# A change to a kernel

A Trainium2 kernel in Tile for eight cores. Each change is traced through the code before it is run; then its result is given, and at the end why.

## The inputs

From the reference program:

~~~python
D_MODEL = 2048
BATCH = 1
SEQ = 256
DEPTH = 2
N_EVEN = (DEPTH + 1) // 2
N_ODD = DEPTH // 2
BRANCH = D_MODEL
MIX_WIDTH = 2 * BRANCH
A_HEAD_DIM = 128
A_HEADS = BRANCH // A_HEAD_DIM
A_CHUNK = 32
B_GROUPS = 8
B_GROUP_DIM = BRANCH // B_GROUPS
C_CONV = 3
D_HEAD_DIM = 64
D_HEADS = BRANCH // D_HEAD_DIM
D_GROUPS = 4
D_HPG = D_HEADS // D_GROUPS
D_STATE = 128
D_CONV = 3
D_CHUNK = 64
D_XBC = BRANCH + 2 * D_GROUPS * D_STATE
EPS = 1e-6
EV_SIZES = (BRANCH, BRANCH, BRANCH, BRANCH, BRANCH, BRANCH, BRANCH)
OD_SIZES = (BRANCH, BRANCH, BRANCH, BRANCH, BRANCH, D_XBC, 2 * D_HEADS)
EV_COLS = sum(EV_SIZES)
OD_COLS = sum(OD_SIZES)
kernel_name = "hybrid_hgrn2_fnet_shortconv_ssd_encoder"
_drawn_inputs = setup_float32
def setup_float32(seed: int = 0) -> dict:
    key = jax.random.key(0)
    ks = jax.random.split(key, 18)
    f32 = jnp.float32
    nrm = lambda k, shape, s: jax.random.normal(k, shape, f32) * s
    dt_init = jnp.exp(jax.random.uniform(ks[14], (N_ODD, 2, D_HEADS), f32)
                      * (np.log(0.1) - np.log(0.001)) + np.log(0.001))
    return {
        "x": nrm(ks[0], (BATCH, SEQ, D_MODEL), 1.0),
        "norm_w": 1.0 + nrm(ks[1], (DEPTH, D_MODEL), 0.02),
        "final_norm_w": 1.0 + nrm(ks[2], (D_MODEL,), 0.02),
        "ev_w_in": nrm(ks[3], (N_EVEN, D_MODEL, EV_COLS), D_MODEL ** -0.5),
        "ev_w_out": nrm(ks[4], (N_EVEN, MIX_WIDTH, D_MODEL), MIX_WIDTH ** -0.5),
        "hgrn_lb_logits": nrm(ks[5], (DEPTH + 1, BRANCH), 0.1),
        "hgrn_norm_w": 1.0 + nrm(ks[6], (N_EVEN, BRANCH), 0.02),
        "fnet_w": nrm(ks[7], (N_EVEN, B_GROUPS, B_GROUP_DIM, B_GROUP_DIM), B_GROUP_DIM ** -0.5),
        "fnet_b": nrm(ks[8], (N_EVEN, BRANCH), 0.01),
        "od_w_in": nrm(ks[9], (N_ODD, D_MODEL, OD_COLS), D_MODEL ** -0.5),
        "od_w_out": nrm(ks[10], (N_ODD, MIX_WIDTH, D_MODEL), MIX_WIDTH ** -0.5),
        "sconv_w": nrm(ks[11], (N_ODD, C_CONV, BRANCH), C_CONV ** -0.5),
        "ssd_conv_w": nrm(ks[12], (N_ODD, D_CONV, D_XBC), D_CONV ** -0.5),
        "ssd_conv_b": nrm(ks[13], (N_ODD, D_XBC), 0.01),
        "ssd_dt_bias": dt_init + jnp.log(-jnp.expm1(-dt_init)),
        "ssd_a_log": jnp.log(jax.random.uniform(ks[15], (N_ODD, 2, D_HEADS), f32, 1.0, 16.0)),
        "ssd_d": 1.0 + nrm(ks[16], (N_ODD, D_HEADS), 0.1),
        "ssd_norm_w": 1.0 + nrm(ks[17], (N_ODD, BRANCH), 0.02),
    }
def setup_float32(seed=0):
    import zlib
    import numpy as np
    out = dict(_drawn_inputs(seed))
    spreads = {}
    factors = {'final_norm_w': 7.647,
     'hgrn_norm_w': 5.823,
     'fnet_b': 25.534,
     'ssd_conv_b': 7.334,
     'ssd_norm_w': 19.548}
    for name, (base, spread) in spreads.items():
        noise = np.random.default_rng([zlib.crc32(name.encode()), seed]).standard_normal(out[name].shape)
        drawn = base * np.exp(spread * noise) if base else spread * noise
        out[name] = __import__('jax').numpy.asarray(drawn.astype(out[name].dtype))
    for name, factor in factors.items():
        out[name] = (out[name] * factor).astype(out[name].dtype)
    return out
def setup_inputs():
    return {k: jnp.asarray(v).astype(jnp.bfloat16) for k, v in setup_float32(0).items()}
~~~

## The kernel

This version passes the check below. Parts that the changes do not touch are left out, as marked.

~~~python
from collections import deque
import numpy as np
import ml_dtypes
import concourse.bass as bass
import concourse.tile as tile
from concourse import mybir
F32 = mybir.dt.float32
BF = mybir.dt.bfloat16
U16 = mybir.dt.uint16
ALU = mybir.AluOpType
ACT = mybir.ActivationFunctionType
AX = mybir.AxisListType
ET = mybir.EngineType
P = 128
T = 256
D = 2048
# ... lines 17 to 37 left out
def kernel(tc, ins, outs):
# ... lines 39 to 41 left out
    with (
        tc.sbuf_pool(name="w", bufs=1) as wp,
        tc.sbuf_pool(name="a", bufs=1) as ap,
        tc.sbuf_pool(name="rot", bufs=2) as rp,
        tc.psum_pool(name="pin", bufs=3) as pin,
        tc.psum_pool(name="pm", bufs=3) as pm,
        tc.psum_pool(name="po", bufs=2) as po,
        tc.manual_schedule(engines={ET.PE, ET.Activation, ET.DVE, ET.Pool, ET.SP}),
    ):
        _body(tc, nc, ins, outs, pid, d_dft, wp, ap, rp, pin, pm, po)
def _body(tc, nc, ins, outs, pid, d_dft, wp, ap, rp, pin, pm, po):
    V, S, G, PE = nc.vector, nc.scalar, nc.gpsimd, nc.tensor
    grp = pid // 2
    par = pid % 2
    SYNC = mybir.DependencyInfo(mybir.DependencyClass.Sync, mybir.DependencyReason.DATA)
    def tl(name, shape, dt, tag=None):
        return ap.tile(shape, dt, name=name, tag="t_" + (tag or name))
    xin = ins["x"][0]
    w1 = ins["ev_w_in"][0].rearrange("(k p) c -> p k c", p=P)
    w2 = ins["od_w_in"][0].rearrange("(k p) c -> p k c", p=P)
# ... lines 62 to 73 stand in the diff
        return wp.tile([P, nk, n], BF, name=name, tag=tag or name)
    def wload(t, src, col, pieces=4):
        st = t.shape[1] // pieces
        return [wdma(t[:, i * st:(i + 1) * st, 0:256], src[:, i * st:(i + 1) * st, bass.ds(col, 256)]) for i in range(pieces)]
    xt = tl("xt", [P, 2, D], BF)
    xv = xin.rearrange("(t p) c -> p t c", p=P)
# ... lines 80 to 82 left out
    W = {nm: wtile("w_" + nm, 16, 264 if nm == "q" else 256) for nm in names}
    sec = {"q": 0, "v": 1, "ff": 2, "fb": 3, "g": 4, "u": 5, "bg": 6}
    def wpiece(nm, i, n=8):
        wdma(W[nm][:, i * n:(i + 1) * n, 0:256], w1[:, i * n:(i + 1) * n, bass.ds(pid * 256 + sec[nm] * 2048, 256)])
    nc.sync.dma_start(out=prow_a[:], in_=ins["norm_w"][0].rearrange("(k p) -> k p", p=P))
    for j in range(5):
        if j < 4:
# ... lines 90 to 96 stand in the diff
    for nm in ("q", "u"):
        for i in range(2):
            wpiece(nm, i)
    dft = tl("dft", [P, 1024], BF)
    wdma(dft[:], d_dft[:])
    fw = tl("fw", [P, 2, 256], BF)
    wdma(fw[:], ins["fnet_w"][0, 0].rearrange("(k p) d -> p k d", p=P))
# ... lines 104 to 108 left out
    wob = wtile("wob", 16, 256)
    woa = wtile("woa", 16, 256)
    wload(wob, wo1[:, 16:32, :], pid * 256, 2)
    wload(woa, wo1[:, 0:16, :], pid * 256)
    W2 = {}
    wdt64 = wtile("wdt64", 16, 64)
# ... lines 115 to 120 stand in the diff
            wdma(W2["z"][:, n0:n0 + 4, 0:256], w2p[:, e, 4 * i:4 * i + 4, bass.ds(pid * 256 + 4 * 2048, 256)])
    wbc = wtile("w_BC", 16, 128, "w_fb")
    held_bc = None
    for e in range(2):
        d = wdma(wbc[:, 8 * e:8 * e + 8, :], w2p[:, e, :, bass.ds(par * 512 + grp * 128 + 6 * 2048, 128)])
        held_bc = held_bc or d
    held = []
    for nm, s, tg in (("xs", 5, "ff"), ("cc", 2, "u"), ("ci", 0, "v"), ("cg", 3, "bg"), ("cb", 1, "g")):
        W2[nm] = wtile("w_" + nm + "2", 16, 256, "w_" + tg)
        held += wload(W2[nm], w2, pid * 256 + s * 2048)
# ... lines 131 to 137 left out
    ident_t = tl("ident", [P, P], BF)
    ident = ident_t[:]
    trib = tl("trib", [P, 2, P], BF)
    G.affine_select(out=ident, in_=ones_b[:, 0:P], pattern=[[1, P]], base=0, channel_multiplier=-1, compare_op=ALU.is_equal, fill=0.0)
    G.dma_start(out=prow[6:8, :], in_=ins["norm_w"][1][bass.ds(pid * 256, 256)].rearrange("(t c) -> t c", c=P))
    G.dma_start(out=prow[8:10, :], in_=ins["hgrn_norm_w"][0].rearrange("(t c) -> t c", c=P))
    G.dma_start(out=prow[10:12, :], in_=ins["fnet_b"][0].rearrange("(t c) -> t c", c=P))
    G.dma_start(out=prow[12:18, :], in_=ins["sconv_w"][0].rearrange("a (t c) -> (a t) c", c=P))
    G.dma_start(out=prow[18:20, :], in_=ins["ssd_norm_w"][0].rearrange("(t c) -> t c", c=P))
    cw = tl("cw", [4, 384], BF)
    G.dma_start(out=cw[0:3, 0:256], in_=ins["ssd_conv_w"][0][:, bass.ds(pid * 256, 256)])
    G.dma_start(out=cw[3:4, 0:256], in_=ins["ssd_conv_b"][:, bass.ds(pid * 256, 256)])
    G.dma_start(out=cw[0:3, 256:384], in_=ins["ssd_conv_w"][0][:, bass.ds(par * 512 + grp * 128 + 2048, 128)])
    G.dma_start(out=cw[3:4, 256:384], in_=ins["ssd_conv_b"][:, bass.ds(par * 512 + grp * 128 + 2048, 128)])
    hv = tl("hv", [P, 20], BF)
    G.dma_start(out=hv[:, 0:8], in_=ins["ssd_dt_bias"][0].rearrange("d h -> (d h)").partition_broadcast(P))
    G.dma_start(out=hv[:, 8:16], in_=ins["ssd_a_log"][0].rearrange("d h -> (d h)").partition_broadcast(P))
    G.dma_start(out=hv[:, 16:20], in_=ins["ssd_d"][0].partition_broadcast(P))
    fnw = tl("fnw", [P, 256], BF)
    G.dma_start(out=fnw[:], in_=ins["final_norm_w"][:].partition_broadcast(P))
    G.affine_select(out=trib[:, 0, :], in_=ones_b[:, 0:P], pattern=[[1, P]], base=0, channel_multiplier=-1, compare_op=ALU.is_ge, fill=0.0)
    G.affine_select(out=trib[:, 1, :], in_=ones_b[:, 0:P], pattern=[[-1, P]], base=0, channel_multiplier=1, compare_op=ALU.is_ge, fill=0.0)
    trif, trirev = trib[:, 0, :], trib[:, 1, :]
# ... lines 161 to 170 left out
    G.memset(mhalf[:], -0.5)
    scd = tl("scd", [P, 2, 4, P], BF)
    G.memset(scd[:], 0.0)
    lgt = [tl("lg" + nm, [P, 2, T + 1], F32) for nm in "fb"]
    V.memset(lgt[1][:, :, 0:1], 0.0)
    identf = tl("identf", [P, P], F32)
    V.tensor_copy(out=identf[:], in_=ident)
    def proj_units(parts, rhs, ks, perm=False, split=True):
# ... lines 179 to 181 left out
        for gi, gk in enumerate(groups):
            for pi, (o, w, c0, m, b) in enumerate(parts):
                for n, (pos, k) in enumerate(gk):
                    def u(o=o, w=w, c0=c0, m=m, k=k, n=n, gi=gi, b=b, kk=(pos if perm else k)):
                        i = PE.matmul(o, lhsT=w[:, kk, c0:c0 + m], rhs=rhs(k), start=(b not in first),
                                      stop=(gi == len(groups) - 1 and n == len(gk) - 1), skip_group_check=True)
                        first.add(b)
                        return i
                    units.append(u)
        return units
    def run(units, n=None):
        n = len(units) if n is None else n
        r = None
        for _ in range(n):
            r = units.pop(0)()
        return r
    def pin_tile(shape=(P, 2, T), dt=F32, name="ps_in"):
        return pin.tile(list(shape), dt, tag="pin", name=name)
    def sec_units(w, rhs, ks, perm=False, split=False):
        ps = pin_tile()
        return ps, proj_units([(ps[:, ct, :], w, ct * P, P, 0) for ct in range(2)], rhs, ks, perm, split)
    def half_units(w, ct, rhs, ks):
        ps = pin_tile((P, T))
        return ps, proj_units([(ps[:], w, ct * P, P, 0)], rhs, ks, split=False)
    K16 = list(range(16))
    x1k = lambda k: xT[:, k, :]
    warm = pm.tile([P, T], F32, tag="pm", name="ps_warm")
    for i in range(15):
        PE.matmul(warm[:], lhsT=ones_b[:, 0:P], rhs=ones_b[:], start=True, stop=True)
    prm_a = tl("prm_a", [P, 16], F32)
    xT = tl("xT", [P, 16, T], BF)
# ... lines 213 to 215 left out
    ps = pm.tile([P, 16], BF, tag="pm", name="ps_pa")
    PE.transpose(ps[:], prow_a[:], ident[0:16, 0:16])
    V.tensor_copy(out=prm_a[:], in_=ps[:])
    ps_f = pin_tile()
    un_f = []
    for j in range(4):
        for ct in range(2):
            for k in range(4 * j, 4 * j + 4):
                def u(ct=ct, k=k):
                    PE.matmul(ps_f[:, ct, :], lhsT=W["ff"][:, k, ct * P:(ct + 1) * P], rhs=xT[:, k, :], start=(k == 0 and ct == 0), stop=(k == 15), skip_group_check=True)
                un_f.append(u)
    def squares(j):
        xs_ = xt[:, :, j * 512:(j + 1) * 512]
# ... lines 229 to 242 stand in the diff
    squares(3)
    ss1 = tl("ss1", [P, 2], F32)
    V.tensor_reduce(out=ss1[:], in_=ssq[:], axis=AX.X, op=ALU.add)
    def rstd_cols(name, ss, n=2):
        ms = tl(name + "_ms", [P, n], F32)
        G.tensor_scalar(out=ms[:], in0=ss, scalar1=1.0 / D, scalar2=EPS, op0=ALU.mult, op1=ALU.add)
        r = tl(name, [P, n], F32)
        G.tensor_tensor(out=r[:], in0=ms[:], in1=mhalf[:, 0:n], op=ALU.pow)
        return r
    def bcast_rows(name, cols):
        ps = pm.tile([P, T], F32, tag="pm", name=name + "_ps")
        for t in range(2):
            dg = rp.tile([P, P], F32, tag="dg", name=name + "_dg")
            V.tensor_scalar(out=dg[:], in0=identf[:], scalar1=cols[:, t:t + 1], scalar2=None, op0=ALU.mult)
            PE.matmul(ps[:, t * P:(t + 1) * P], lhsT=ones_f[:], rhs=dg[:], start=True, stop=True)
        r = tl(name, [P, T], F32)
        V.tensor_copy(out=r[:], in_=ps[:])
        return r
    def rb2x(rb):
        return rb[:].unsqueeze(1).to_broadcast([P, 2, T])
    rs1 = rstd_cols("rs1", ss1[:])
# ... lines 264 to 274 stand in the diff
    V.tensor_tensor(out=lm[:], in0=lg3[:, 0, :], in1=lg3[:, 1, :], op=ALU.max)
    V.tensor_tensor(out=lm[:], in0=lm[:], in1=lg3[:, 2, :], op=ALU.max)
    V.tensor_tensor(out=lt[:], in0=lg3, in1=lm[:].unsqueeze(1).to_broadcast([P, 3, 2]), op=ALU.subtract)
    S.activation(out=lt[:], in_=lt[:], func=ACT.Exp)
    lsum = tl("lsum", [P, 2], F32)
    V.tensor_tensor(out=lsum[:], in0=lt[:, 0, :], in1=lt[:, 1, :], op=ALU.add)
    V.tensor_tensor(out=lsum[:], in0=lsum[:], in1=lt[:, 2, :], op=ALU.add)
    V.reciprocal(out=lsum[:], in_=lsum[:])
    lb = tl("lb", [P, 2], F32)
    V.tensor_tensor(out=lb[:], in0=lt[:, 0, :], in1=lsum[:], op=ALU.mult)
# ... lines 285 to 287 left out
    V.tensor_scalar(out=Av[:], in0=lb[:], scalar1=0.5, scalar2=0.5, op0=ALU.mult, op1=ALU.add)
    V.tensor_scalar(out=Bv[:], in0=lb[:], scalar1=-0.5, scalar2=0.5, op0=ALU.mult, op1=ALU.add)
    V.tensor_scalar(out=nBv[:], in0=lb[:], scalar1=0.5, scalar2=-0.5, op0=ALU.mult, op1=ALU.add)
    def gate_a(ps, fwd):
        nm = "f" if fwd else "b"
        z = rp.tile([P, 2, T], F32, tag="z", name="z" + nm)
        V.tensor_tensor(out=z[:], in0=ps[:], in1=rb2x(rb1), op=ALU.mult)
        th = rp.tile([P, 2, T], F32, tag="th", name="th" + nm)
        S.activation(out=th[:], in_=z[:], func=ACT.Tanh, scale=0.5)
        key = tl("key" + nm, [P, 2, T], BF)
        for h in range(2):
            V.tensor_scalar(out=key[:, h, :], in0=th[:, h, :], scalar1=nBv[:, h:h + 1], scalar2=Bv[:, h:h + 1], op0=ALU.mult, op1=ALU.add)
        return th, key
    def gate_b(th, fwd):
        lg = lgt[0] if fwd else lgt[1]
        for h in range(2):
            S.activation(out=lg[:, h, 1:T + 1], in_=th[:, h, :], func=ACT.Ln, scale=Bv[:, h:h + 1], bias=Av[:, h:h + 1])
    def gate_c(fwd):
        nm = "f" if fwd else "b"
        lg = lgt[0] if fwd else lgt[1]
        cum = tl("cum" + nm, [P, 2, T], F32)
        for h in range(2):
            V.tensor_tensor_scan(out=cum[:, h, :], data0=ones256[:], data1=(lg[:, h, 1:T + 1] if fwd else lg[:, h, 0:T]), initial=0.0, op0=ALU.mult, op1=ALU.add)
        c8 = cum[:].rearrange("p h (c t) -> p (h c) t", t=64)
        dd = tl("dd" + nm, [P, 8, 64], F32)
        midb = c8[:, :, 31:32].to_broadcast([P, 8, 64])
        if fwd:
            V.tensor_tensor(out=dd[:], in0=c8, in1=midb, op=ALU.subtract)
        else:
            V.tensor_tensor(out=dd[:], in0=midb, in1=c8, op=ALU.subtract)
        r = cum[:].rearrange("p h (c t) -> p h c t", t=64)[:, :, :, 31]
        rp_ = cum[:].rearrange("p h (c s t) -> p h c s t", s=2, t=64)[:, :, :, :, 31]
        ed = tl("ed" + nm, [P, 2, 4], F32)
        V.tensor_tensor(out=ed[:, :, 0:2], in0=rp_[:, :, :, 1], in1=rp_[:, :, :, 0], op=ALU.subtract)
        if fwd:
            V.tensor_tensor(out=ed[:, :, 2:4], in0=r[:, :, 2:3].to_broadcast([P, 2, 2]), in1=r[:, :, 0:2], op=ALU.subtract)
        else:
            V.tensor_tensor(out=ed[:, :, 2:4], in0=r[:, :, 2:4], in1=r[:, :, 1:2].to_broadcast([P, 2, 2]), op=ALU.subtract)
        eq = tl("eq" + nm, [P, 2, T], BF)
        ek = tl("ek" + nm, [P, 2, T], BF)
        ee = tl("ee" + nm, [P, 2, 4], F32)
        ddv = dd[:].rearrange("p (h c) t -> p h (c t)", h=2)
        S.activation(out=ek[:], in_=ddv, func=ACT.Exp, scale=-1.0)
        S.activation(out=ee[:], in_=ed[:], func=ACT.Exp)
        S.activation(out=eq[:], in_=ddv, func=ACT.Exp)
        return dict(eq=eq, ek=ek, ee=ee)
    def gate_k(g, key, fwd):
        nm = "f" if fwd else "b"
        ee = g["ee"]
        ki = tl("ki" + nm, [P, 2, T], BF)
        V.tensor_tensor(out=ki[:], in0=key[:], in1=g["ek"][:], op=ALU.mult)
        k1 = tl("k1" + nm, [P, 2, 2, 64], BF)
        k2 = tl("k2" + nm, [P, 2, 2, 64], BF)
        kv = ki[:].rearrange("p h (c s t) -> p h c s t", s=2, t=64)
        G.tensor_tensor(out=k1[:], in0=kv[:, :, :, 0 if fwd else 1, :], in1=ee[:, :, 0:2].unsqueeze(3).to_broadcast([P, 2, 2, 64]), op=ALU.mult)
        G.tensor_tensor(out=k2[:], in0=kv[:, :, 0 if fwd else 1, :, :], in1=ee[:, :, 2:4].unsqueeze(3).to_broadcast([P, 2, 2, 64]), op=ALU.mult)
        g.update(ki=ki, k1=k1, k2=k2)
    def gate_q(g, q, fwd):
        nm = "f" if fwd else "b"
        qi = tl("qi" + nm, [P, 2, T], BF)
        V.tensor_tensor(out=qi[:], in0=q[:], in1=g["eq"][:], op=ALU.mult)
        q2 = tl("q2" + nm, [P, 2, 64], BF)
        c0, e = (192, 1) if fwd else (0, 0)
        V.tensor_tensor(out=q2[:], in0=qi[:, :, c0:c0 + 64], in1=g["ee"][:, :, e:e + 1].to_broadcast([P, 2, 64]), op=ALU.mult)
        g.update(qi=qi, q2=q2)
    thf, keyf = gate_a(ps_f, True)
    run(un)
    thb, keyb = gate_a(ps_b, False)
# ... lines 356 to 358 left out
    gf = gate_c(True)
    gate_k(gf, keyf, True)
    ps_q, un = sec_units(W["q"], x1k, K16, split=True)
    run(un)
    qb = tl("qb", [P, 2, T], BF)
    V.tensor_tensor(out=qb[:], in0=ps_q[:], in1=rb2x(rb1), op=ALU.mult)
    gate_q(gf, qb, True)
    hmask = tl("hmask", [P, 4, P], U16)
    for q in range(4):
# ... lines 368 to 378 stand in the diff
        for cs in range(2):
# ... lines 380 to 385 stand in the diff
    for i in range(3):
        PE.transpose(ps[:, 20 + 4 * i:24 + 4 * i], cw[:, i * P:(i + 1) * P], ident[0:4, 0:4])
    V.tensor_copy(out=prm[:], in_=ps[:, 6:20])
    cprm = tl("cprm", [P, 3, 4], F32)
    V.tensor_copy(out=cprm[:], in_=ps[:, 20:32].rearrange("p (i a) -> p i a", a=4))
# ... lines 391 to 395 left out
    V.tensor_scalar(out=hnwh[:], in0=prm[:, 2:4], scalar1=0.5, scalar2=None, op0=ALU.mult)
# ... lines 397 to 399 left out
    a12 = tl("a12", [P, 2, 512], BF)
    def v_mm(t):
        for k in range(16):
            PE.matmul(ps_v[:, t, :], lhsT=xT[:, k, t * P:(t + 1) * P], rhs=W["v"][:, k, 0:256], start=(k == 0), stop=(k == 15))
    def fnet_a(t):
        ps = pm.tile([P, 512], F32, tag="pm", name="ps_a")
# ... lines 406 to 412 stand in the diff
        for n, g in enumerate((gf, gb)):
            for t in range(2):
                PE.matmul(ps[:, 2 * n + t, :], lhsT=g["ki"][:, h, t * P:(t + 1) * P], rhs=g["qi"][:, h, t * P:(t + 1) * P], start=True, stop=True)
            for t in range(2):
                if n == 0:
                    PE.matmul(ps[0:64, t, 64:128], lhsT=g["k1"][:, h, t, :], rhs=g["qi"][:, h, t * P + 64:(t + 1) * P], start=True, stop=True)
                else:
                    PE.matmul(ps[64:128, 2 + t, 0:64], lhsT=g["k1"][:, h, t, :], rhs=g["qi"][:, h, t * P:t * P + 64], start=True, stop=True)
            if n == 0:
                PE.matmul(psx[:, 0, 0:64], lhsT=g["k2"][:, h, :, :], rhs=g["qi"][:, h, 128:192], start=True, stop=True)
                PE.matmul(psx[:, 0, 64:128], lhsT=g["k2"][:, h, :, :], rhs=g["q2"][:, h, :], start=True, stop=True)
            else:
                PE.matmul(psx[:, 1, 0:64], lhsT=g["k2"][:, h, :, :], rhs=g["q2"][:, h, :], start=True, stop=True)
                PE.matmul(psx[:, 1, 64:128], lhsT=g["k2"][:, h, :, :], rhs=g["qi"][:, h, 64:128], start=True, stop=True)
        V.copy_predicated(out=scd[:, h, :, :], mask=hmask[:], data=ps[:])
        S.copy(out=scx[:, 2 * h:2 * h + 2, :], in_=psx[:])
    v_mm(0)
    fnet_a(0)
    fnet_a(1)
# ... lines 432 to 447 stand in the diff
    run(un, 2)
    pso = po.tile([P, 2, T], F32, tag="po", name="ps_o")
    for h in range(2):
        vh = lambda t: vt[:, t, h * P:(h + 1) * P]
        for t in range(2):
# ... lines 453 to 457 left out
    S.activation(out=osq[:], in_=pso[:], func=ACT.Square)
    run(un, 7)
    psn = pm.tile([P, 2, T], F32, tag="pm", name="ps_n")
    PE.matmul(psn[:], lhsT=mean_b[:], rhs=osq[:], start=True, stop=True)
    orr = tl("orr", [P, 2, T], F32)
    S.activation(out=orr[:], in_=psn[:], func=ACT.Ln, bias=eps_c[:, 0:1])
    S.activation(out=orr[:], in_=orr[:], func=ACT.Exp, scale=-0.5)
    S.preload_act_table_set("exp_and_others")
    run(un)
    resT = tl("resT", [P, 2, T], BF)
    resw = tl("resw", [P, 2, T], F32)
    def silu2(ps, rb, name):
        r = rp.tile([P, T], F32, tag="slg", name="sl" + name)
        z = rp.tile([P, T], F32, tag="z", name="z" + name)
        V.tensor_tensor(out=z[:], in0=ps, in1=rb[:], op=ALU.mult)
        th = rp.tile([P, T], F32, tag="th", name="th" + name)
        S.activation(out=th[:], in_=z[:], func=ACT.Tanh, scale=0.5)
        V.scalar_tensor_tensor(out=r[:], in0=th[:], scalar=1.0, in1=z[:], op0=ALU.add, op1=ALU.mult)
        return r
# ... lines 477 to 489 left out
    with tc.collective(replica_groups=[list(range(8))], shared_outs=[g[:] for g in uniq], sems=len(order)) as cc:
# ... lines 491 to 495 left out
        def b_out(ct, ps):
            sl = silu2(ps[:], rb1, f"bg{ct}")
            V.tensor_tensor(out=bo[ct][:], in0=fnb2[:, ct, :], in1=sl[:], op=ALU.mult)
            bcast(f"b{ct}", bo[ct][:])
        on = tl("on", [P, 2, T], F32)
# ... lines 501 to 503 left out
        ps_bg1, un = half_units(W["bg"], 1, x1k, K16)
        run(un)
        b_out(1, ps_bg1)
        ao = [tl(f"ao{h}", [P, T], BF) for h in range(2)]
        for h in range(2):
            ps_g, un = half_units(W["g"], h, x1k, K16)
            run(un)
            sl = silu2(ps_g[:], rb1, f"g{h}")
            V.tensor_tensor(out=ao[h][:], in0=on[:, h, :], in1=sl[:], op=ALU.mult)
            bcast(f"a{h}", ao[h][:])
        ps = pm.tile([P, 2, T], BF, tag="pm", name="ps_res")
        for ct in range(2):
            for t in range(2):
                PE.transpose(ps[:, ct, t * P:(t + 1) * P], xres[:, t, ct * P:(ct + 1) * P], ident)
        V.tensor_copy(out=resT[:], in_=ps[:])
        for ct in range(2):
# ... lines 520 to 522 left out
        for i in range(3):
            for a in range(3):
                G.tensor_scalar(out=dgw[:, i, a, :], in0=ident, scalar1=cprm[:, i, a:a + 1], scalar2=1.0, op0=ALU.mult, op1=ALU.mult)
        oneh = tl("oneh", [P, 8], BF)
        V.tensor_tensor(out=oneh[:], in0=ident[:, 0:8], in1=ident[:, 32:40], op=ALU.add)
        V.tensor_tensor(out=oneh[:], in0=oneh[:], in1=ident[:, 64:72], op=ALU.add)
        sel = tl("sel", [P, 8, P], BF, "cumf")
        V.tensor_copy(out=sel[:], in_=oneh[:].unsqueeze(2).to_broadcast([P, 8, P]))
        hb = tl("hb", [P, 3], F32)
        V.tensor_scalar(out=hb[:], in0=cprm[:, :, 3], scalar1=0.5, scalar2=None, op0=ALU.mult)
# ... lines 533 to 538 left out
        V.tensor_copy(out=hvf[:], in_=hv[:])
        nega = tl("nega", [P, 8], F32)
        S.activation(out=nega[:], in_=hvf[:, 8:16], func=ACT.Exp)
        V.tensor_scalar(out=nega[:], in0=nega[:], scalar1=-1.0, scalar2=None, op0=ALU.mult)
# ... lines 543 to 545 left out
        for d in range(2):
            V.tensor_copy(out=W2["z"][:, :, 256 + 4 * d:260 + 4 * d], in_=wdt64[:, :, bass.ds(pid * 4 + 32 * d, 4)])
# ... lines 548 to 560 left out
        x1f = tl("x1f", [P, 2, T], F32, "ddf")
        xsq = tl("xsq", [P, 2, T], BF, "osq")
        def h_out(ct):
            V.scalar_tensor_tensor(out=h1[ct][:], in0=ps1[ct][:], scalar=n1w(ct), in1=resw[:, ct, :], op0=ALU.mult, op1=ALU.add)
            bcast(f"h{ct}", h1[ct][:])
            V.tensor_tensor(out=x1f[:, ct, :], in0=ps1[ct][:], in1=resT[:, ct, :], op=ALU.add)
            S.activation(out=xsq[:, ct, :], in_=x1f[:, ct, :], func=ACT.Square)
# ... lines 568 to 570 left out
        tc.add_manual_dep(held_bc.ins, first_a.ins.name, SYNC, reason="keep the queues free for the exchange")
# ... lines 572 to 575 left out
        x2k = lambda k: gx[k % 2][:, k // 2, :]
        KO = [2 * r for r in range(8)] + [2 * r + 1 for r in range(8)]
        ps_z = [pin_tile((P, 264), name=f"ps_z{t}") for t in range(2)]
        def z_mm(t, e):
            i = None
            for n in range(8 * e, 8 * e + 8):
                j = PE.matmul(ps_z[t][:], lhsT=x2k(KO[n])[:, t * P:(t + 1) * P], rhs=W2["z"][:, n, :], start=(n == 0), stop=(n == 15))
                i = i or j
            return i
        ps_bc = pin_tile((P, T))
        u_bc = proj_units([(ps_bc[:], wbc, 0, P, 0)], x2k, KO, perm=True, split=True)
        z_mm(0, 0)
        pss = pm.tile([P, 2], F32, tag="pm", name="ps_ss")
        z_mm(1, 0)
        for t in range(2):
            for ct in range(2):
                PE.matmul(pss[:, t:t + 1], lhsT=xsq[:, ct, t * P:(t + 1) * P], rhs=one_b, start=(ct == 0), stop=(ct == 1))
# ... lines 593 to 600 stand in the diff
        V.tensor_reduce(out=ssum[:], in_=gss[:].rearrange("p r t -> p t r"), axis=AX.X, op=ALU.add)
        rs2 = rstd_cols("rs2", ssum[:])
        rb2 = bcast_rows("rb2", rs2)
        run(u_bc)
        dz = tl("dz", [P, 2, 8], F32)
        for t in range(2):
            V.scalar_tensor_tensor(out=dz[:, t, :], in0=ps_z[t][:, 256:264], scalar=rs2[:, t:t + 1], in1=hvf[:, 0:8], op0=ALU.mult, op1=ALU.add)
        rb2q = tl("rb2q", [P, T], F32)
        G.tensor_tensor(out=rb2q[:], in0=rb2[:], in1=rb2[:], op=ALU.mult)
        V.tensor_tensor(out=xbp[:, 2, 1:T + 1], in0=ps_bc[:], in1=rb2[:], op=ALU.mult)
        dab = tl("dab", [P, 2, 8], F32)
        S.activation(out=dab[:], in_=dz[:], func=ACT.Abs)
        S.activation(out=dab[:], in_=dab[:], func=ACT.Exp, scale=-1.0)
        S.activation(out=dab[:], in_=dab[:], func=ACT.Ln, bias=1.0)
        xbc = tl("xbc", [P, 3, T], BF, "cumb")
        def sigmoid(u):
            S.activation(out=u, in_=u, func=ACT.Exp, scale=-1.0)
            S.activation(out=u, in_=u, func=ACT.Ln, bias=1.0)
            S.activation(out=u, in_=u, func=ACT.Exp, scale=-1.0)
        def conv(cs):
            n = len(cs)
            ps = pm.tile([P, n, T], F32, tag="pm", name="ps_cv")
# ... lines 623 to 629 stand in the diff
            return ps, u
        def conv_out(cs, ps, u):
            for q, i in enumerate(cs):
                V.scalar_tensor_tensor(out=xbc[:, i, :], in0=ps[:, q, :], scalar=cprm[:, i, 3:4], in1=u[:, q, :], op0=ALU.add, op1=ALU.mult)
        ps_xs, u_xs = sec_units(W2["xs"], x2k, K16)
        run(u_xs, 5)
        cv = conv((2,))
        dtv = tl("dtv", [P, 2, 8], F32)
        V.scalar_tensor_tensor(out=dtv[:], in0=dz[:], scalar=0.0, in1=dab[:], op0=ALU.max, op1=ALU.add)
        dta = tl("dta", [P, 2, 8], F32)
        V.tensor_tensor(out=dta[:], in0=dtv[:], in1=nega[:].unsqueeze(1).to_broadcast([P, 2, 8]), op=ALU.mult)
        dhl = tl("dhl", [P, 2, 2, 8], BF)
        V.tensor_copy(out=dhl[:, 0], in_=dta[:])
        V.tensor_tensor(out=dhl[:, 1], in0=dta[:], in1=dhl[:, 0], op=ALU.subtract)
# ... lines 644 to 646 left out
        conv_out((2,), *cv)
        bcast("bc", xbc[:, 2, :])
        sigmoid(slz[:])
        run(u_xs, 7)
        psR = pm.tile([P, 2, 2, 8], F32, tag="pm", name="ps_R")
# ... lines 652 to 655 left out
        Rc = tl("Rc", [P, 2, 8], F32)
        ex = tl("ex", [P, 2, 2, 4], F32)
        V.tensor_copy(out=Rc[:, :, 0:4], in_=psR[:, :, 0, 0:4])
        V.tensor_copy(out=Rc[:, :, 4:8], in_=psR[:, :, 1, 4:8])
        V.tensor_copy(out=r3[:, :, 0:8], in_=Rc[:])
        rr = tl("rr", [P, 2, 8], F32)
        V.tensor_tensor(out=rr[:], in0=Rc[:], in1=r3[:, :, 0:8], op=ALU.subtract)
        V.tensor_copy(out=r3[:, :, 32:40], in_=rr[:])
        V.tensor_tensor(out=r3[:, :, 64:72], in0=rr[:], in1=r3[:, :, 32:40], op=ALU.subtract)
        negR = tl("negR", [P, 2, 8], F32)
        V.tensor_scalar(out=negR[:], in0=Rc[:], scalar1=-1.0, scalar2=None, op0=ALU.mult)
        V.tensor_copy(out=ex[:, 0, 0, :], in_=Rc[:, 0, 4:8])
        V.tensor_copy(out=ex[:, 0, 1, :], in_=Rc[:, 1, 0:4])
        V.tensor_tensor(out=ex[:, 1, 0, :], in0=psR[:, 0, 1, 0:4], in1=dta[:, 0, 0:4], op=ALU.subtract)
        V.tensor_tensor(out=ex[:, 1, 1, :], in0=psR[:, 1, 0, 4:8], in1=dta[:, 1, 4:8], op=ALU.subtract)
        S.activation(out=ex[:], in_=ex[:], func=ACT.Exp)
        for t in range(2):
            V.scalar_tensor_tensor(out=slz[:, t, :], in0=ps_z[t][:, 0:256], scalar=rs2[:, t:t + 1], in1=slz[:, t, :], op0=ALU.mult, op1=ALU.mult)
        run(u_xs, 12)
        pr3 = pm.tile([96, 2, P], BF, tag="pm", name="ps_r3")
        for t in range(2):
            PE.transpose(pr3[:, t, :], r3[:, t, :], ident)
        R3 = tl("R3", [96, 2, P], BF, "k1f")
        V.tensor_copy(out=R3[:], in_=pr3[:])
        run(u_xs)
        V.tensor_tensor(out=xbp[:, 0:2, 1:T + 1], in0=ps_xs[:], in1=rb2x(rb2), op=ALU.mult)
        cbm = tl("cbm", [P, 2, 2, P], BF, "lgsp")
        cbo = tl("cbo", [P, 2, P], BF, "k1b")
        xd = tl("xd", [P, 2, 2, 256], BF, "a12")
        xo = tl("xo", [P, 2, 256], BF, "ekb")
        xD = tl("xD", [P, 2, 256], F32, "fnb2")
        def l_mm(h):
            pl = pm.tile([P, 2, 2, P], F32, tag="pm", name="ps_L")
# ... lines 689 to 752 stand in the diff
            for t in range(2):
                for d in range(2):
                    PE.matmul(psyd[ct][:, t, c0:c0 + 64], lhsT=Wt[:, d, t, :], rhs=xd[:, t, d, h * 64:(h + 1) * 64], start=(d == 0), stop=(d == 1))
        yt = tl("yt", [P, 2, 256], F32, "orr")
        y2 = tl("y2", [P, 2, 256], BF, "eqb")
        ssp = tl("ssp", [P, 2, 2], F32)
        do = [tl(f"do{ct}", [P, T], BF, f"bo{ct}") for ct in range(2)]
        def d_out(ct):
            cs = slice(ct * P, (ct + 1) * P)
            V.tensor_tensor(out=yt[:, :, cs], in0=psyd[ct][:], in1=pre[:, :, cs], op=ALU.add)
# ... lines 763 to 765 left out
        def d_send(ct):
            ps = pm.tile([P, T], BF, tag="pm", name="ps_yt")
            for t in range(2):
                PE.transpose(ps[:, t * P:(t + 1) * P], y2[:, t, ct * P:(ct + 1) * P], ident)
            V.tensor_scalar(out=do[ct][:], in0=ps[:], scalar1=snw(ct), scalar2=None, op0=ALU.mult)
            bcast(f"d{ct}", do[ct][:])
        for h in range(4):
# ... lines 773 to 779 stand in the diff
        ss3 = tl("ss3", [P, 2], F32)
        V.tensor_reduce(out=ss3[:], in_=ssp[:], axis=AX.X, op=ALU.add)
        bcast("ds", ss3[:])
        S.preload_act_table_set("exp_and_others")
        run(un)
        V.tensor_tensor(out=up[:, :, 1:T + 1], in0=ps_ci[:], in1=ccv[:], op=ALU.mult)
        cvo = tl("cvo", [P, 2, T], F32, "m12")
        for ct in range(2):
            V.tensor_scalar(out=cvo[:, ct, :], in0=up[:, ct, 0:T], scalar1=scw(0, ct), scalar2=None, op0=ALU.mult)
# ... lines 789 to 805 stand in the diff
        for ct in range(2):
            ps_cb, un = half_units(W2["cb"], ct, x2k, K16)
            run(un)
            V.tensor_tensor(out=co[ct][:], in0=ps_cb[:], in1=cvo[:, ct, :], op=ALU.mult)
            bcast(f"c{ct}", co[ct][:])
        dsum = tl("dsum", [P, 2], F32)
        V.tensor_reduce(out=dsum[:], in_=gds[:].rearrange("p r t -> p t r"), axis=AX.X, op=ALU.add)
# ... lines 813 to 815 left out
        x2f = tl("x2f", [P, 2, 256], F32, "pre")
# ... lines 817 to 829 left out
        def finish(t, psc, c0, n, dst, nm, ss=None):
            cs = slice(c0, c0 + n)
            V.tensor_tensor(out=x2f[:, t, cs], in0=psc[:], in1=xd2[:, t, cs], op=ALU.add)
# ... lines 833 to 837 left out
        def final_rstd(t):
            fs = tl(f"fsum{t}", [P, 1], F32)
            V.tensor_reduce(out=fs[:], in_=gfs[t][:], axis=AX.XY, op=ALU.add)
            rf = tl(f"rsf{t}", [P, 1], F32)
            S.activation(out=rf[:], in_=fs[:], func=ACT.Ln, scale=1.0 / D, bias=eps_c[:, 0:1])
            S.activation(out=rf[:], in_=rf[:], func=ACT.Exp, scale=-0.5)
            return rf
# ... lines 845 to 847 left out
        run(us)
        V.scalar_tensor_tensor(out=xd2[:, 0, :], in0=psd[:], scalar=rsd[:, 0:1], in1=x1t[:, 0, :], op0=ALU.mult, op1=ALU.add)
        psd1, us = od(1)
        run(us, 6)
        psc = oc(0, 0, 256)
        finish(0, psc, 0, 256, fin[0][:], "f0", ("fs0", ss4[:, 0, 0:1]))
        run(us)
# ... lines 855 to 863 stand in the diff
        rf1 = final_rstd(1)
        ot1 = tl("ot1", [P, 8, 256], BF, "xT")
        V.tensor_scalar(out=ot1[:, :, 0:P], in0=gx1h[0], scalar1=rf1[:], scalar2=None, op0=ALU.mult)
        S.activation(out=ot1[:, 0:3, P:256], in_=gx1h[1][:, 0:3, :], func=ACT.Identity, scale=rf1[:])
        V.tensor_scalar(out=ot1[:, 3:8, P:256], in0=gx1h[1][:, 3:8, :], scalar1=rf1[:], scalar2=None, op0=ALU.mult)
        emit(1, ot1)
~~~

## The check

Each version is built for the chip and then run in the instruction-level simulator with its race detector on. The run must end, and the outputs must be finite and agree with the reference within bounds. A version can fail by a data race, a semaphore race, a deadlock, NaN or inf, wrong values, a read of memory that it has not written, or a refusal by the build. The simulator fills memory that was never written with NaN and refuses most reads of bytes that still belong to an earlier tile. Tile gives a tile its slot at its first write; tiles of one tag take their slots in the order in which the code first writes them, while other ready work may be reordered; a deadlock over slots is found when the kernel is built.

## Change 1, to the kernel above

~~~diff
--- before.py
+++ after.py
@@ -62,12 +62,13 @@
     w2p = ins["od_w_in"][0].rearrange("(k e p) c -> p e k c", p=P, e=2)
     wo1 = ins["ev_w_out"][0].rearrange("(k p) c -> p k c", p=P)
     wo2 = ins["od_w_out"][0].rearrange("(k p) c -> p k c", p=P)
-    lag = deque(maxlen=2)
-    throttle = [False]
+    lag = deque(maxlen=8)
+    throttle = [0]
     def wdma(out, in_):
         i = nc.sync.dma_start(out=out, in_=in_)
-        if throttle[0] and len(lag) == 2:
-            tc.add_manual_dep(i.ins, lag[0].ins.name, SYNC, reason="weight prefetch depth")
+        depth = throttle[0]
+        if depth and len(lag) >= depth:
+            tc.add_manual_dep(i.ins, lag[-depth].ins.name, SYNC, reason="weight prefetch depth")
         lag.append(i)
         return i
     def wtile(name, nk, n, tag=None):
@@ -90,7 +91,7 @@
             nc.sync.dma_start(out=xt[:, :, j * 512:(j + 1) * 512], in_=xv[:, :, j * 512:(j + 1) * 512])
         if j > 0:
             wpiece("ff", j - 1, 4)
-    throttle[0] = True
+    throttle[0] = 4
     wpiece("fb", 0)
     nc.sync.dma_start(out=prow[0:6, :], in_=ins["hgrn_lb_logits"][:].rearrange("a (t c) -> (a t) c", c=P))
     wpiece("fb", 1)
@@ -115,6 +116,7 @@
     for e in range(2):
         wdma(wdt64[:, 8 * e:8 * e + 8, :], w2p[:, e, :, 6 * 2048 + 1024:6 * 2048 + 1088])
     W2["z"] = wtile("w_z2", 16, 264, "w_q")
+    throttle[0] = 3
     for e in range(2):
         for i in range(2):
             n0 = 8 * e + 4 * i
@@ -229,14 +231,14 @@
         S.activation(out=junk[:], in_=xs_[:, 0, :], func=ACT.Square, accum_out=ssq[:, 0, j:j + 1])
         V.scalar_tensor_tensor(out=junk2[:], in0=xs_[:, 1, :], scalar=1.0, in1=xs_[:, 1, :], op0=ALU.mult, op1=ALU.mult, accum_out=ssq[:, 1, j:j + 1])
     for j in range(4):
-        ps = pm.tile([P, 4, T], BF, tag="pm", name="ps_x")
+        pd = [pm.tile([P, 2, T], BF, tag="pm", name="ps_x"), po.tile([P, 2, T], BF, tag="po", name="ps_x2")]
         for q in range(4):
             k = 4 * j + q
             for t in range(2):
-                PE.transpose(ps[:, q, t * P:(t + 1) * P], xt[:, t, k * P:(k + 1) * P], ident)
-        V.tensor_tensor(out=xT[:, 4 * j:4 * j + 2, :], in0=ps[:, 0:2, :], in1=prm_a[:, 4 * j:4 * j + 2].unsqueeze(2).to_broadcast([P, 2, T]), op=ALU.mult)
+                PE.transpose(pd[q // 2][:, q % 2, t * P:(t + 1) * P], xt[:, t, k * P:(k + 1) * P], ident)
+        V.tensor_tensor(out=xT[:, 4 * j:4 * j + 2, :], in0=pd[0][:], in1=prm_a[:, 4 * j:4 * j + 2].unsqueeze(2).to_broadcast([P, 2, T]), op=ALU.mult)
         for q in (2, 3):
-            S.activation(out=xT[:, 4 * j + q, :], in_=ps[:, q, :], func=ACT.Identity, scale=prm_a[:, 4 * j + q:4 * j + q + 1])
+            S.activation(out=xT[:, 4 * j + q, :], in_=pd[1][:, q - 2, :], func=ACT.Identity, scale=prm_a[:, 4 * j + q:4 * j + q + 1])
         if j >= 1:
             squares(j - 1)
             run(un_f, 8)
@@ -264,11 +266,11 @@
     run(un_f)
     ps_b, un = sec_units(W["fb"], x1k, K16, split=True)
     run(un, 16)
+    rb1 = bcast_rows("rb1", rs1)
     prm_l = tl("prm_l", [P, 6], F32)
     ps = pm.tile([P, 6], BF, tag="pm", name="ps_pl")
     PE.transpose(ps[:], prow[0:6, :], ident[0:6, 0:6])
     V.tensor_copy(out=prm_l[:], in_=ps[:])
-    rb1 = bcast_rows("rb1", rs1)
     lt = tl("lt", [P, 3, 2], F32)
     lm = tl("lm", [P, 2], F32)
     lg3 = prm_l[:].rearrange("p (a t) -> p a t", t=2)
@@ -368,11 +370,8 @@
         G.tensor_copy(out=hmask[:, q, :], in_=(trif if q < 2 else trirev))
     ps_u, un = sec_units(W["u"], x1k, K16)
     run(un)
-    gb = gate_c(False)
     uT = tl("uT", [P, 2, T], BF)
     V.tensor_tensor(out=uT[:], in0=ps_u[:], in1=rb2x(rb1), op=ALU.mult)
-    gate_k(gb, keyb, False)
-    gate_q(gb, qb, False)
     m12 = tl("m12", [P, 2, 512], BF)
     for ct in range(2):
         ps = pm.tile([P, 512], F32, tag="pm", name="ps_m")
@@ -380,6 +379,9 @@
             for kk in range(2):
                 PE.matmul(ps[:, cs * 256:(cs + 1) * 256], lhsT=dft[:, cs * 512 + kk * 256 + ct * P: cs * 512 + kk * 256 + ct * P + P], rhs=fw[:, kk, :], start=(kk == 0), stop=(kk == 1))
         S.copy(out=m12[:, ct, :], in_=ps[:])
+    gb = gate_c(False)
+    gate_k(gb, keyb, False)
+    gate_q(gb, qb, False)
     prm = tl("prm", [P, 14], F32)
     ps = pm.tile([P, 32], BF, tag="pm", name="ps_pb")
     PE.transpose(ps[:, 0:20], prow[:], ident[0:20, 0:20])
@@ -406,7 +408,7 @@
         for ct in range(2):
             PE.matmul(ps[:], lhsT=uT[:, ct, t * P:(t + 1) * P], rhs=m12[:, ct, :], start=(ct == 0), stop=(ct == 1))
         S.copy(out=a12[:, t, 0:256], in_=ps[:, 0:256])
-        V.tensor_scalar(out=a12[:, t, 256:512], in0=ps[:, 256:512], scalar1=-1.0, scalar2=None, op0=ALU.mult)
+        S.mul(out=a12[:, t, 256:512], in_=ps[:, 256:512], mul=-1.0)
     def score_mm(h):
         ps = pm.tile([P, 4, P], F32, tag="pm", name="ps_s")
         psx = pm.tile([P, 2, P], F32, tag="pm", name="ps_sx")
@@ -432,16 +434,18 @@
     v_mm(1)
     for t in range(2):
         V.tensor_scalar(out=vt[:, t, :], in0=ps_v[:, t, :], scalar1=rs1[:, t:t + 1], scalar2=None, op0=ALU.mult)
-    score_mm(0)
-    score_mm(1)
     psy = po.tile([P, 2, T], F32, tag="po", name="ps_y")
     fnb2 = tl("fnb2", [P, 2, T], F32)
-    for ct in range(2):
+    def fnet_y(ct):
         n = 0
         for cs in range(2):
             for t in range(2):
                 PE.matmul(psy[:, ct, :], lhsT=a12[:, t, cs * 256 + ct * P: cs * 256 + (ct + 1) * P], rhs=dft[:, cs * 512 + t * 256: cs * 512 + (t + 1) * 256], start=(n == 0), stop=(n == 3))
                 n += 1
+    score_mm(0)
+    fnet_y(0)
+    score_mm(1)
+    fnet_y(1)
     for ct in range(2):
         V.tensor_scalar(out=fnb2[:, ct, :], in0=psy[:, ct, :], scalar1=fnb(ct), scalar2=0.5, op0=ALU.add, op1=ALU.mult)
     ps_bg0, un = half_units(W["bg"], 0, x1k, K16)
@@ -593,8 +597,9 @@
         ss2 = tl("ss2", [P, 2], F32)
         V.tensor_copy(out=ss2[:], in_=pss[:])
         bcast("ss", ss2[:])
-        run(u_bc, 8)
-        first_h = z_mm(0, 1)
+        first_h = run(u_bc, 1)
+        run(u_bc, 7)
+        z_mm(0, 1)
         tc.add_manual_dep(held[0].ins, first_h.ins.name, SYNC, reason="keep the queues free for the exchange")
         z_mm(1, 1)
         ssum = tl("ssum", [P, 2], F32)
@@ -623,7 +628,7 @@
             for q, i in enumerate(cs):
                 for a in range(3):
                     PE.matmul(ps[:, q, :], lhsT=dgw[:, i, a, :], rhs=xbp[:, i, a:a + T], start=(a == 0), stop=(a == 2))
-            u = rp.tile([P, n, T], F32, tag="z", name="u_cv")
+            u = rp.tile([P, n, T], F32, tag="th", name="u_cv")
             for q, i in enumerate(cs):
                 V.tensor_scalar(out=u[:, q, :], in0=ps[:, q, :], scalar1=cprm[:, i, 3:4], scalar2=-40.0, op0=ALU.add, op1=ALU.max)
             sigmoid(u[:])
@@ -689,64 +694,77 @@
             for d in range(2):
                 PE.matmul(pl[:, d], lhsT=sel[0:96, 4 * d + h, :], rhs=R3[:], start=True, stop=True)
             dl = rp.tile([P, 2, 2, P], F32, tag="z", name="dl")
-            for t in range(2):
-                V.tensor_scalar(out=dl[:, 0, t, :], in0=pl[:, 0, t, :], scalar1=negR[:, t, h:h + 1], scalar2=0.0, op0=ALU.add, op1=ALU.min)
-                S.activation(out=dl[:, 1, t, :], in_=pl[:, 1, t, :], func=ACT.Relu, scale=-1.0, bias=Rc[:, t, 4 + h:5 + h])
+            for d in range(2):
+                for t in range(2):
+                    c = 4 * d + h
+                    if h % 2 == 0:
+                        V.tensor_scalar(out=dl[:, d, t, :], in0=pl[:, d, t, :], scalar1=negR[:, t, c:c + 1], scalar2=0.0, op0=ALU.add, op1=ALU.min)
+                    else:
+                        S.activation(out=dl[:, d, t, :], in_=pl[:, d, t, :], func=ACT.Relu, scale=-1.0, bias=Rc[:, t, c:c + 1])
+            return dl
+        def l_exp(h, dl):
             L = tl(f"L{h}", [P, 2, 2, P], BF, ("keyf", "keyb", "kif", "kib")[h])
-            S.activation(out=L[:, 1], in_=dl[:, 1], func=ACT.Exp, scale=-1.0)
-            S.activation(out=L[:, 0], in_=dl[:, 0], func=ACT.Exp)
+            S.activation(out=L[:], in_=dl[:], func=ACT.Exp, scale=(1.0 if h % 2 == 0 else -1.0))
             return L
+        def l_w(h):
+            V.tensor_tensor(out=Ls[h][:], in0=Ls[h][:], in1=cbm[:], op=ALU.mult)
+        Ls = [None] * 4
+        bcl = tl("bcl", [P, 2, T], BF, "ekf")
         ps_cc, un = sec_units(W2["cc"], x2k, K16)
         run(un, 2)
-        Ls = [l_mm(0)]
-        run(un, 5)
+        dl1 = l_mm(1)
+        dl0 = l_mm(0)
+        run(un, 3)
         cv = conv((0, 1))
-        run(un, 3)
-        Ls.append(l_mm(1))
-        bcl = tl("bcl", [P, 2, T], BF, "ekf")
+        Ls[1] = l_exp(1, dl1)
+        Ls[0] = l_exp(0, dl0)
         V.tensor_copy(out=bcl[:], in_=gath_b[0][:, bass.ds(grp * 2, 2), :])
-        conv_out((0, 1), *cv)
-        run(un, 8)
+        run(un, 7)
         pcb = pm.tile([P, 2, T], F32, tag="pm", name="ps_cb")
         for jt in range(2):
             PE.matmul(pcb[:, jt, :], lhsT=bcl[:, 0, jt * P:(jt + 1) * P], rhs=bcl[:, 1, :], start=True, stop=True)
+        conv_out((0, 1), *cv)
+        for t in range(2):
+            V.tensor_tensor(out=cbm[:, :, t, :], in0=pcb[:, t, t * P:(t + 1) * P].unsqueeze(1).to_broadcast([P, 2, P]), in1=trib[:], op=ALU.mult)
         for t in range(2):
             S.copy(out=cbo[:, t, :], in_=pcb[:, t, (1 - t) * P:(2 - t) * P])
-        for t in range(2):
-            V.tensor_tensor(out=cbm[:, :, t, :], in0=pcb[:, t, t * P:(t + 1) * P].unsqueeze(1).to_broadcast([P, 2, P]), in1=trib[:], op=ALU.mult)
-        run(un, 4)
+        run(un, 8)
+        dl3 = l_mm(3)
+        dl2 = l_mm(2)
+        run(un, 6)
         pxt = pm.tile([P, 2, 256], BF, tag="pm", name="ps_xt")
         for t in range(2):
             for ct in range(2):
                 PE.transpose(pxt[:, t, ct * P:(ct + 1) * P], xbc[:, ct, t * P:(t + 1) * P], ident)
         xtok = tl("xtok", [P, 2, 256], BF, "eqf")
         S.copy(out=xtok[:], in_=pxt[:])
+        Ls[3] = l_exp(3, dl3)
+        Ls[2] = l_exp(2, dl2)
         h4 = lambda a: a.rearrange("p (h c) -> p h c", h=4)
         b4 = lambda a: a.unsqueeze(2).to_broadcast([P, 4, 64])
+        l_w(0)
+        l_w(1)
         for t in range(2):
             V.tensor_tensor(out=h4(xd[:, t, t, :]), in0=h4(xtok[:, t, :]), in1=b4(dtv[:, t, 4 * t:4 * t + 4]), op=ALU.mult)
             G.tensor_tensor(out=h4(xd[:, t, 1 - t, :]), in0=h4(xtok[:, t, :]), in1=b4(dtv[:, t, 4 - 4 * t:8 - 4 * t]), op=ALU.mult)
         for t in range(2):
             V.tensor_tensor(out=h4(xo[:, t, :]), in0=h4(xd[:, t, t, :]), in1=b4(ex[:, 1, t, :]), op=ALU.mult)
             G.tensor_tensor(out=h4(xD[:, t, :]), in0=h4(xtok[:, t, :]), in1=b4(hvf[:, 16:20]), op=ALU.mult)
-        run(un, 4)
-        Ls.append(l_mm(2))
+        l_w(2)
+        l_w(3)
         run(un)
         ccv = tl("ccv", [P, 2, T], F32, "on")
-        V.tensor_tensor(out=ccv[:], in0=ps_cc[:], in1=rb2x(rb2q), op=ALU.mult)
-        Ls.append(l_mm(3))
         ps_ci, un = sec_units(W2["ci"], x2k, K16)
-        run(un, 4)
-        for h in range(4):
-            V.tensor_tensor(out=Ls[h][:], in0=Ls[h][:], in1=cbm[:], op=ALU.mult)
+        run(un, 6)
         psyo = pm.tile([P, 2, 256], F32, tag="pm", name="ps_yo")
         pre = tl("pre", [P, 2, 256], F32)
         for t in range(2):
             PE.matmul(psyo[:, 1 - t, :], lhsT=cbo[:, t, :], rhs=xo[:, t, :], start=True, stop=True)
         for t in range(2):
-            V.tensor_tensor(out=h4(pre[:, t, :]), in0=h4(psyo[:, t, :]), in1=b4(ex[:, 0, t, :]), op=ALU.mult)
-        G.tensor_tensor(out=pre[:], in0=pre[:], in1=xD[:], op=ALU.add)
-        run(un, 4)
+            for h in range(4):
+                hs = slice(64 * h, 64 * h + 64)
+                V.scalar_tensor_tensor(out=pre[:, t, hs], in0=psyo[:, t, hs], scalar=ex[:, 0, t, h:h + 1], in1=xD[:, t, hs], op0=ALU.mult, op1=ALU.add)
+        run(un, 2)
         psyd = [po.tile([P, 2, P], F32, tag="po", name=f"ps_yd{ct}") for ct in range(2)]
         def y_head(h, Wt):
             ct, c0 = h // 2, 64 * (h % 2)
@@ -773,7 +791,8 @@
             y_head(h, Ls[h])
             if h % 2:
                 d_out(h // 2)
-        run(un, 10)
+        V.tensor_tensor(out=ccv[:], in0=ps_cc[:], in1=rb2x(rb2q), op=ALU.mult)
+        run(un, 9)
         d_send(0)
         run(un, 4)
         d_send(1)
@@ -789,17 +808,18 @@
             V.scalar_tensor_tensor(out=cvo[:, ct, :], in0=up[:, ct, 1:T + 1], scalar=scw(1, ct), in1=cvo[:, ct, :], op0=ALU.mult, op1=ALU.add)
             V.scalar_tensor_tensor(out=cvo[:, ct, :], in0=up[:, ct, 2:T + 2], scalar=scw(2, ct), in1=cvo[:, ct, :], op0=ALU.mult, op1=ALU.add)
         V.scalar_tensor_tensor(out=cvo[:], in0=cvo[:], scalar=0.5, in1=rb2x(rb2), op0=ALU.mult, op1=ALU.mult)
-        ps_cg, un = sec_units(W2["cg"], x2k, K16)
-        run(un, 16)
-        psr = pm.tile([P, 2, 256], F32, tag="pm", name="ps_r")
-        for t in range(2):
-            for ct in range(2):
-                PE.transpose(psr[:, t, ct * P:(ct + 1) * P], x1f[:, ct, t * P:(t + 1) * P], identf[:])
-        x1t = tl("x1t", [P, 2, 256], F32, "ddb")
-        S.copy(out=x1t[:], in_=psr[:])
-        run(un)
         for ct in range(2):
-            sl = silu2(ps_cg[:, ct, :], rb2, f"cg{ct}")
+            ps_cg, un = half_units(W2["cg"], ct, x2k, K16)
+            run(un, 8)
+            if ct == 0:
+                psr = pm.tile([P, 2, 256], F32, tag="pm", name="ps_r")
+                for t in range(2):
+                    for c in range(2):
+                        PE.transpose(psr[:, t, c * P:(c + 1) * P], x1f[:, c, t * P:(t + 1) * P], identf[:])
+                x1t = tl("x1t", [P, 2, 256], F32, "ddb")
+                S.copy(out=x1t[:], in_=psr[:])
+            run(un)
+            sl = silu2(ps_cg[:], rb2, f"cg{ct}")
             V.tensor_tensor(out=cvo[:, ct, :], in0=cvo[:, ct, :], in1=sl[:], op=ALU.mult)
         S.preload_act_table_set("natural_log_exp_and_others")
         co = [tl(f"co{ct}", [P, T], BF, f"ao{ct}") for ct in range(2)]
@@ -855,9 +875,9 @@
         V.scalar_tensor_tensor(out=xd2[:, 1, :], in0=psd1[:], scalar=rsd[:, 1:2], in1=x1t[:, 1, :], op0=ALU.mult, op1=ALU.add)
         psc = oc(1, 0, P)
         finish(1, psc, 0, P, fin[1][:, 0:P], "f1")
+        rf0 = final_rstd(0)
         psc = oc(1, P, P)
         finish(1, psc, P, P, fint[:], "f2", ("fs1", ss4[:, 1, :]))
-        rf0 = final_rstd(0)
         ot0 = tl("ot0", [P, 8, 256], BF, "xt")
         V.tensor_scalar(out=ot0[:], in0=gx[0][:], scalar1=rf0[:], scalar2=None, op0=ALU.mult)
         emit(0, ot0)
~~~

### Trace

1. Hunks in the diff's order.
 a. `lag` grows to 8 entries; `throttle` becomes a depth (0, 4, later 3).
 b. `ps_x` splits into a pm tile and a po tile, each `[P, 2, T]` BF.
 c. `rb1 = bcast_rows(...)` moves ahead of `ps_pl` (tag pm).
 d. `gate_c`/`gate_k`/`gate_q` for the backward direction move after `m12`.
 e. The second half of `a12` moves from Vector to `S.mul`.
 f. `psy` matmuls become `fnet_y(ct)`, interleaved with `score_mm`.
 g. `first_h` becomes the first `u_bc` matmul.
 h. `u_cv` moves from rp tag z to th.
 i. `l_mm` splits by head parity, with `l_exp` and `l_w` separate; heads run 1, 0, 3, 2; `pre` is fused; `ccv` moves later.
 j. `ps_cg` becomes two half tiles in pin.
 k. `rf0` moves before the last `oc`.

2. Throttle. With depth 4, `lag[-depth]` is the DMA four before the new one, since the append comes afterwards. At `throttle[0] = 4` the four "ff" pieces are in `lag`, so the first "fb" piece waits on ff piece 0. With depth 3 the z pieces wait three back. The deque holds 8, so indices -4 and -3 always exist when the length test passes. Every such edge points to an earlier DMA of the same issuing engine, so no cycle arises. Data correctness rests on Tile's own edges, not on these.

3. Split transposes. q = 0, 1 go to `pd[0]`, rows 0 and 1; q = 2, 3 go to `pd[1]`, rows `q % 2` = 0, 1. Vector reads `pd[0][:]` with shape `[P, 2, T]`, matching its output. ScalarE reads `pd[1][:, q - 2, :]`, rows 0, 1. Each transpose writes 128 contiguous 2-byte elements at a 256-byte multiple, an even aligned run as the Trainium skill's PSUM page requires. Does po run out? Two slots; j = 2 needs the slot of j = 0, released by two ScalarE reads that depend on nothing later on PE. Later po tiles come after all four are read. Bank total is unchanged at 3 + 3 + 2.

4. `rb1` early. `rs1` is made just after `rstd_cols` is defined, ahead of `run(un_f)`. `ones_f` sits in left-out lines, but the old position was only four lines later in the same stretch. The pm slots used are `rb1_ps` then `ps_pl`, each with a Vector reader that needs no later PE work. Closed.

5. Backward gate. Between old and new places only `uT` and `m12` are made, and neither reads `gb`. `gate_c(False)` reads `lgt[1]`, and `gate_q` reads `qb`, written earlier. First use of `gb` is in `score_mm`, after the new place. The `m12` copies on ScalarE depend on PE and on `dft`/`fw`, so the exponentials queued behind them do not block them. Closed.

6. `S.mul(out=a12[:, t, 256:512], in_=ps[:, 256:512], mul=-1.0)`. ScalarE may read fp32 PSUM and write bf16 SBUF. Multiplying by a constant is listed for this engine. The value is still the negated half. The keyword name `mul` is not shown elsewhere in the printed code; a small residual risk.

7. `fnet_y`. `psy` is one 2 KiB bank with two column halves. `start` for ct = 1 clears the bank's bits, not its data, and ct = 0 has already ended with n = 3. `score_mm(1)` between them writes pm banks only. `n` is local and reset. `fnb2` reads both after `fnet_y(1)`. pm: `score_mm` takes two tiles at a time; their readers are Vector `copy_predicated` and `S.copy`, waiting only on earlier matmuls. Correct.

8. `first_h`. `run(u_bc, 1)` returns the matmul. `held[0]` on the sync queue waits for it. Could that close a cycle? The matmul needs `wbc`, whose DMAs precede `held[0]` on that queue and wait only for `first_a`, and one chunk of `gx`, as did `z_mm(0, 0)` before it. The old `first_h` was later on PE than this one, so whatever let it run lets the new one run. `run(u_bc, 7)` completes the same eight. `z_mm(0, 1)` still starts at n = 8 with `start` false, in its own bank. Closed.

9. `l_mm` values. Old: d = 0 gives min(pl - Rc[h], 0), then exp; d = 1 gives relu(Rc[4+h] - pl), then exp(-x). New c = 4d + h: for h = 0, c = 0, 4, `negR` and min, scale 1.0; for h = 1, c = 1, 5, Relu and scale -1.0; h = 3, c = 3, 7. `negR` and `Rc` are `[P, 2, 8]`, fully written. Each is exp(min(pl - Rc, 0)). Same values.

10. Slots around `l_mm`. z (2): dl1, dl0, dl3, dl2. dl3 needs dl1 released by `l_exp(1)`, queued on ScalarE ahead of dl3's Relus; dl2, on Vector, needs `l_exp(0)`. Those exponentials sit behind `sigmoid(u)` of `conv((0, 1))`, which needs Vector's clamp, queued before dl2, and PE's convolution. pm (3): pl1, pl0, `ps_cv`, then pcb after a pl is read, pl3, pl2, pxt, psyo. Could `ps_cv` hold pl2 back? It is freed by `conv_out`, on Vector before dl2, whose inputs precede. pxt needs the next free slot; pcb is freed by `cbm` and `cbo`, both queued earlier. No cycle. With `u_cv` in th the z tag no longer mixes with it; th was already `[P, 2, T]` F32, so it does not grow.

11. `l_w`. `cbm` for both t is written before any `l_w`. `l_w(0)`, `l_w(1)` follow `l_exp(0)`, `l_exp(1)` in program order; `l_w(2)` and `l_w(3)` follow theirs, which wait behind the `xtok` copy. That copy needs pxt, which needs `conv_out`, issued earlier on Vector. All four are multiplied before `y_head`, and `Ls` has every index filled.

12. Fused `pre`. psyo times `ex[:, 0, t, h]` plus `xD`, over columns 64h to 64h + 64: the same as `b4` followed by the Pool add. One PSUM tensor input, one SBUF input, a pointer scalar: legal. `xD` is written whole by Pool earlier, with a Tile edge to Vector.

13. Unit counts. cc: 2 + 3 + 7 + 8 + 6 = 26 of 32, and `run(un)` ends it before `ccv`. ci: 6 + 2 + 9 + 4 = 21, rest by `run(un)`. pin (3): `ps_cc` lives longer, until `ccv` after `d_out`. `ps_ci` needs a third slot while cc is alive; z0 and z1 are freed by the `slz` products, earlier on Vector. No PE instruction ahead of `ccv`'s inputs needs the cc slot. `up` reads `ccv` after it is written.

14. cg halves. Each is `[P, T]`, 16 units: 8, then the rest. Slots come from xs, cc and ci, all read earlier on Vector. `psr` and `x1t` are made once, at ct = 0, before the readers of `x1t` in the output stage. `silu2(ps_cg[:], ...)` keeps its shape.

15. `rf0` early. It reads `gfs[0]`, fed by every core's "fs0", sent in `finish(0, ...)` before this point. Could cores wait on one another? Each sends fs0 before waiting, so none depends on a later f2 or fs1. The order of `bcast` calls is unchanged. How the exchange buffers map to names is left out; the printed lines change no send order, and `bcl` still follows the "bc" gather.

16. Forecast: no fault found. The riskiest new access is the reuse of z and pm slots by `dl3`/`dl2`; it closes because `l_exp(1)` and `l_exp(0)` are issued before `l_mm(3)` and `l_mm(2)` and wait only on earlier work. The remaining risk lies in the exchange lines left out and in the `mul` keyword. The version is expected to pass.

Verdict before the run: it passes the check (chance of passing: 88 in 100).

### Result

The version passed the check.

## Why change 1 passed

A near version deadlocked:

~~~text
concourse.bass_interp.DeadlockException: Deadlock detected!
Tile u_cv_1180 (needed by I-1181, InstTensorScalarPtr from kernel.py::633) is waiting for a slot of tag 'z' of pool 'rot' (bufs=2); all of that tag's slots are held by dl_1157, dl_1165.
If the tiles on a line above must be live at the same time, raise bufs= for their tag or give some of them another tag.
Core 0, ins I-1182, InstTensorScalarPtr from kernel.py::633 deadlocked waiting for instruction I-1181, InstTensorScalarPtr from kernel.py::633 to start in instruction I-1182
[cut]
~~~

From that version to this one:

~~~diff
--- before.py
+++ after.py
@@ -629,5 +629,5 @@
                 for a in range(3):
                     PE.matmul(ps[:, q, :], lhsT=dgw[:, i, a, :], rhs=xbp[:, i, a:a + T], start=(a == 0), stop=(a == 2))
-            u = rp.tile([P, n, T], F32, tag="z", name="u_cv")
+            u = rp.tile([P, n, T], F32, tag="th", name="u_cv")
             for q, i in enumerate(cs):
                 V.tensor_scalar(out=u[:, q, :], in0=ps[:, q, :], scalar1=cprm[:, i, 3:4], scalar2=-40.0, op0=ALU.add, op1=ALU.max)
~~~

The tightest place is `cv = conv((0, 1))` between `dl1 = l_mm(1)`, `dl0 = l_mm(0)` and `Ls[1] = l_exp(1, dl1)`, `Ls[0] = l_exp(0, dl0)`. Tag z of pool `rot` has two slots, and the two `dl` tiles hold both until those exponentials have read them. On ScalarE the exponentials stand after `sigmoid(u[:])`, which needs `u` from Vector's clamps.

`u = rp.tile([P, n, T], F32, tag="th", name="u_cv")` keeps `u_cv` out of that pair. The tag th is free there: the `th` tiles of `gate_a` and `silu2` were read earlier, and the `u_cv` of `conv((2,))` takes one of its two slots at most (the results of `silu2` have a tag of their own, slg).

The near version differs only in `tag="z"` on that line. Its message names `u_cv_1180` waiting for z, with the slots "held by dl_1157, dl_1165", which are the tiles of heads 1 and 0, the only `dl` tiles written before that point. I-1181 is the first clamp and cannot start, and I-1182, likely the second, waits for it. The clamps need a slot, the slot needs an exponential, the exponential is behind the sigmoid, and the sigmoid needs the clamps.

The deciding rule comes from the code's order and the message: a tile gets no slot while all slots of its tag have readers that depend on it. Tile finds such a deadlock at build, so the near version gives no program.

On a chip. No chip run of this version is shown, and a pass in the simulator leaves that open.

The trace in hindsight. The forecast was right. Step 10 decided it: it placed the exponentials "behind `sigmoid(u)`" and noted that z "no longer mixes" with `u_cv`. It did not trace the cycle that z would give, and checked th for size, not free slots.

Step 5 is false: "First use of `gb` is in `score_mm`"; `gate_k(gb, keyb, False)` uses it first, though it moved along. Step 8 is false: the `wbc` DMAs "wait only for `first_a`"; the printed edge to `first_a` is on `held_bc`, the first of two, and `wdma` adds an edge to the DMA three back. Step 7 is too narrow where it has the readers "waiting only on earlier matmuls": `copy_predicated` also reads `hmask`, which Pool copies earlier in the code. None of these changes the result.

Steps 4 and 15 rested partly on left-out lines. The pass settles the doubts about the keyword `mul` and the exchange lines in the simulator.

To carry over. When tiles are held across other work that takes a slot of the same tag, count the live tiles against `bufs`, and check whether the readers that free them stand, on their engine, behind the new tile's own consumer.
